# A change to a kernel

A Trainium2 kernel in Tile. Each change is traced through the code before it is run; then its result is given, and at the end why.

## The inputs

From the reference program:

~~~python
D_MODEL = 1024
BATCH = 1
SEQ = 1024
DEPTH = 1
SSM_WIDTH = D_MODEL // 2
SSM_GROUP = 16
SSM_GROUPS = SSM_WIDTH // SSM_GROUP
SSM_STATE = 64
DT_MIN = 0.001
DT_MAX = 0.1
HEAD_DIM = 64
HEADS_PER_GROUP = 4
ATTN_PATTERNS = ((128, 1), (512, 4), (2048, 16))
N_HEADS = HEADS_PER_GROUP * len(ATTN_PATTERNS)
ATTN_WIDTH = N_HEADS * HEAD_DIM
ATTN_OUT_WIDTH = HEADS_PER_GROUP * HEAD_DIM
ROPE_THETA = 10000.0
N_BRANCHES = 2
IN_WIDTH = SSM_WIDTH + 3 * ATTN_WIDTH + N_BRANCHES * D_MODEL
D_FF = -(-8 * D_MODEL // (3 * 256)) * 256
CONV_WIDTH = 3
LN_EPS = 1e-5
NEG_INF = -1e30
DEEPNORM_ALPHA = (2 * DEPTH) ** 0.25
DEEPNORM_BETA = (8 * DEPTH) ** -0.25
kernel_name = "hybrid_s5_dilated_attn_convffn_deepnorm"
~~~

The reference program's inputs, by name, type and shape:

~~~text
x: float32 [1, 1024, 1024]
positions: int32 [1, 1024]
w_in: float32 [1, 1024, 4864]
b_in: float32 [1, 4864]
ssm_lam_re: float32 [1, 2, 32, 64]
ssm_lam_im: float32 [1, 2, 32, 64]
ssm_log_dt: float32 [1, 2, 32]
ssm_b_re: float32 [1, 2, 32, 64, 16]
ssm_b_im: float32 [1, 2, 32, 64, 16]
ssm_c_re: float32 [1, 2, 32, 16, 64]
ssm_c_im: float32 [1, 2, 32, 16, 64]
ssm_d: float32 [1, 512]
w_glu_v: float32 [1, 512, 1024]
w_glu_g: float32 [1, 512, 1024]
w_attn_br: float32 [1, 256, 1024]
w_out: float32 [1, 1024, 1024]
ln1_g: float32 [1, 1024]
ln1_b: float32 [1, 1024]
w_up: float32 [1, 1024, 5632]
conv_w: float32 [1, 3, 5632]
conv_b: float32 [1, 5632]
w_down: float32 [1, 2816, 1024]
ln2_g: float32 [1, 1024]
ln2_b: float32 [1, 1024]
~~~

## The kernel

This version passes the check below. Parts that the changes do not touch are left out, as marked.

~~~python
import math
from contextlib import ExitStack
import numpy as np
import concourse.bass as bass
from concourse import mybir
F32 = mybir.dt.float32
F32R = mybir.dt.float32r
I32 = mybir.dt.int32
AF = mybir.ActivationFunctionType
ALU = mybir.AluOpType
PSUM = bass.MemoryType.PSUM
DRAM = bass.MemoryType.DRAM
P = 128
S = 1024
D = 1024
KT = 8
NG = 32
NST = 64
NCH = 16
SSMW = 512
HD = 64
NFF = 22
ALPHA = 2.0 ** 0.25
EPS = 1e-5
RMAGIC = 12582912.0
NEG = -1e30
TCK = {"schedule_with_timeline_sim": True}
DILS = (1, 4, 16)
LAG = 3
GATES0 = 8
KEEP = 5
def _parts(value, bits, n):
    out, rest = [], value
    for _ in range(n - 1):
        e = math.floor(math.log2(abs(rest))) - bits + 1
        p = math.floor(rest / 2.0 ** e) * 2.0 ** e
        out.append(p)
        rest -= p
    out.append(float(np.float32(rest)))
    return out
PI_PARTS = _parts(math.pi, 8, 4)
TWO_PI_PARTS = [2.0 * p for p in PI_PARTS]
INV_PI = float(np.float32(1.0 / math.pi))
INV_2PI = float(np.float32(0.5 / math.pi))
TWO_PI_DN = float(np.nextafter(np.float32(2.0 * math.pi), np.float32(0)))
if TWO_PI_DN * 0.5 > math.pi:
    TWO_PI_DN = float(np.nextafter(np.float32(TWO_PI_DN), np.float32(0)))
PI_DN = float(np.nextafter(np.float32(math.pi), np.float32(0)))
_OUTS = [((S, D), "float32")]
# ... lines 50 to 67 left out
def prepare(inp):
# ... lines 69 to 77 left out
    def ftiles(m):
        n = m.shape[1] // P
        return c(m.reshape(-1, P, n, P).transpose(2, 1, 0, 3).reshape(n, P, -1))
    o["wq"] = ftiles(w[:, 512:1280])
    o["wk"] = ftiles(w[:, 1280:2048])
# ... lines 83 to 89 left out
    o["lam"] = c(np.tile(np.concatenate(lam, axis=1), (2, 1)))
# ... lines 91 to 107 left out
class K:
    def __init__(self, tc, A, out, dbg=None):
        self.tc, self.nc, self.A, self.out, self.dbg = tc, tc.nc, A, out, dbg or {}
        self.pinned = False
    def pool(self, name, bufs, space=bass.MemoryType.SB, side=None):
        return self.tc.tile_pool(name=name, bufs=bufs, space=space, side=side, reuse_waits="tile")
    def tt(self, out, a, b, op, eng=None):
        (eng or self.nc.vector).tensor_tensor(out, a, b, op)
    def ts(self, out, a, s1, op0, s2=None, op1=None, eng=None):
        e = eng or self.nc.vector
        if op1 is None:
            e.tensor_scalar(out, a, s1, None, op0)
        else:
            e.tensor_scalar(out, a, s1, s2, op0, op1)
    def stt(self, out, a, s, b, op0, op1):
        self.nc.vector.scalar_tensor_tensor(out, a, s, b, op0, op1)
    def act(self, out, a, f, **kw):
        self.nc.scalar.activation(out, a, f, **kw)
    def split(self, raw, hi, lo, lo_eng):
        self.act(hi, raw, AF.Copy)
        lo_eng.tensor_tensor(lo, raw, hi.bitcast(F32), ALU.subtract)
    def load_w(self, src, eng=None, keep=None):
        nc, r = self.nc, self.ring
        raw = r.tile([P, 1024], F32, tag="raw", name="raw")
        nc.sync.dma_start(raw, src)
        if keep:
            self.n_kept = getattr(self, "n_kept", 0) + 1
        hi, lo = ((keep.tile([P, 1024], F32R, name=f"w{t}{self.n_kept}") if keep else r.tile([P, 1024], F32R, tag=t, name=f"w{t}"))
                  for t in ("hi", "lo"))
        self.split(raw, hi, lo, eng or nc.gpsimd)
        return hi, lo
    def mm(self, *args, **kw):
        self.pin(self.nc.tensor.matmul(*args, **kw))
    def transpose(self, out, a):
        self.pin(self.nc.tensor.transpose(out, a, self.ident))
    def pin(self, ins):
        if self.pinned:
            self.tc.keep_in_program_order(ins)
    def mm3_steps(self, ps, terms):
        n = len(terms)
        for i, (ah, al, bh, bl) in enumerate(terms):
            self.mm(ps, ah, bh, start=(i == 0), stop=False)
            yield
            self.mm(ps, ah, bl, start=False, stop=False)
            yield
            self.mm(ps, al, bh, start=False, stop=(i == n - 1))
            yield
    def mm3(self, ps, terms):
        for _ in self.mm3_steps(ps, terms):
            pass
    def rint(self, out, a):
        self.ts(out, a, RMAGIC, ALU.add, RMAGIC, ALU.subtract)
    def run(self, upto="all"):
        tc, nc, A = self.tc, self.nc, self.A
        with ExitStack() as ctx:
            cst = ctx.enter_context(self.pool("cst", 1))
            self.ring = ctx.enter_context(self.pool("ring", 3))
            dram = ctx.enter_context(tc.tile_pool(name="dram", bufs=1, space=DRAM))
            self.gd = [dram.tile([P, S], F32, name=f"gd{i}") for i in range(16)]
            self.qkd = [dram.tile([192, S], F32, name=f"qkd{i}") for i in range(12)]
            self.csd = [dram.tile([P, 256], F32, name=f"csd{i}") for i in range(3)]
            self.vd = [dram.tile([S, 256], F32, name=f"vd{i}") for i in range(3)]
            self.zd = [dram.tile([P, 1024], F32, name=f"zd{i}") for i in range(4)]
            self.hd = [dram.tile([P, D], F32, name=f"hd{i}") for i in range(8)]
            self.kd = [dram.tile([P, 240], F32, name=f"kd{i}") for i in range(8)]
            self.atd = [dram.tile([S, 264], F32, name=f"atd{i}") for i in range(2)]
            cbig = cst.tile([P, 320 + 3 * P], F32, name="cbig")
            self.csm = csm = cst.tile([P, 8], F32, name="csm")
# ... lines 176 to 183 left out
            with ExitStack() as cx:
# ... lines 185 to 188 left out
                for k in range(KT):
                    self.xh.append(xp.tile([P, S], F32R, name=f"xh{k}"))
                    self.xl.append(xp.tile([P, S], F32R, name=f"xl{k}"))
# ... lines 192 to 195 left out
                        self.feature_tile(A["wk"][2 * gi + pr], self.bq[:, 6 + 2 * gi + pr:7 + 2 * gi + pr], self.qkd[6 + 2 * gi + pr])
# ... lines 197 to 202 left out
                def gates():
                    for i in range(GATES0, 16):
                        yield from self.feature_steps(A["wg"][i], self.bg[:, i:i + 1], self.gd[i], i == 15)
                self.attention_phase(atp, gates(), (16 - GATES0) * 48)
            mp = right.enter_context(self.pool("mp", 1, side="right"))
            self.mh = mp.tile([P, KT, S], F32R, name="mh")
            self.ml = mp.tile([P, KT, S], F32R, name="ml")
# ... lines 210 to 212 left out
    def feature_tile(self, *args):
        for _ in self.feature_steps(*args):
            pass
    def feature_steps(self, src, bias, dst, last=False):
# ... lines 217 to 219 left out
        cols = [slice(512 * h, 512 * h + 512) for h in range(2)]
        pss = [self.psg.tile([P, 512], F32, tag="a", name="psg") for _ in range(2)]
# ... lines 222 to 229 left out
        for h in range(2):
            c, ps = cols[h], pss[h]
            yield from steps[h]
            o = self.gsb.tile([P, 512], F32, tag="g", name="gout")
# ... lines 234 to 241 left out
    def v_tiles(self, gi):
# ... lines 243 to 245 left out
        for i in range(0, 8, 2):
            o = self.gsb.tile([P, 2, 256], F32, tag="g", name="vout")
            ps = self.psg.tile([P, 2, 256], F32, tag="a", name="psv")
            for e in range(2):
                c = slice(P * (i + e), P * (i + e) + P)
                self.mm3(ps[:, e], [(self.xh[k][:, c], self.xl[k][:, c], wv[k // 4][0][:, k % 4], wv[k // 4][1][:, k % 4])
                                    for k in range(KT)])
            self.tt(o, ps, self.bv[:, 256 * gi:256 * gi + 256].unsqueeze(1).to_broadcast([P, 2, 256]), ALU.add)
            nc.sync.dma_start(self.vd[gi][P * i:P * i + 2 * P, :].rearrange("(e p) f -> p e f", e=2), o)
    def ssm_phase(self, cs, bp):
        tc, nc, A = self.tc, self.nc, self.A
        co = cs.enter_context(self.pool("co", 1))
        self.utm = co.tile([P, NG, 8, NCH], F32, name="utm")
        wts = {}
        with self.pool("xraw", 1) as xr:
            raws = []
            for q in range(2):
                rw = xr.tile([P, 1024], F32, name=f"rawu{q}")
                raws.append(rw)
                for a in range(4):
                    kt = 4 * q + a
                    c = slice(256 * a, 256 * a + 256)
                    nc.sync.dma_start(rw[:, c], A["wu"][0, q][:, c])
                    rx = xr.tile([P, S], F32, name=f"rawx{kt}")
                    raws.append(rx)
                    if kt == 0:
                        for h in range(2):
                            cc = slice(512 * h, 512 * h + 512)
                            nc.sync.dma_start(rx[:, cc], A["xT"][kt][:, cc])
                    else:
                        nc.sync.dma_start(rx, A["xT"][kt])
            bud = co.tile([P, 2, SSMW], F32, name="bud")
            lam = co.tile([P, 2, 64], F32, name="lam")
            ldt = co.tile([P, 64], F32, name="ldt")
# ... lines 280 to 282 left out
            for q in range(2):
                hi = self.ring.tile([P, 1024], F32R, tag="hi", name="uhi")
                lo = self.ring.tile([P, 1024], F32R, tag="lo", name="ulo")
                wts[0, q] = hi, lo
                for a in range(4):
                    kt = 4 * q + a
                    c = slice(256 * a, 256 * a + 256)
                    nc.vector.tensor_copy(hi[:, c], raws[5 * q][:, c])
                    self.tt(lo[:, c], raws[5 * q][:, c], hi[:, c].bitcast(F32), ALU.subtract)
                    for h in range(2 if kt == 0 else 1):
                        cc = slice(512 * h, 512 * h + 512) if kt == 0 else slice(0, S)
                        self.split(raws[5 * q + 1 + a][:, cc], self.xh[kt][:, cc], self.xl[kt][:, cc], nc.vector)
        nc.sync.dma_start(self.cbig, A["cbig"])
# ... lines 296 to 298 left out
        bqg = bp.tile([P, 28], F32, name="bqg")
        self.bq, self.bg = bqg[:, 0:12], bqg[:, 12:28]
        self.bv = bp.tile([P, 768], F32, name="bvt")
# ... lines 302 to 304 left out
        with self.pool("psu", 4, space=PSUM) as psu:
            def evac(s2, half, ps):
                c = slice(256 * half, 256 * half + 256)
                for j in range(2):
                    self.tt(self.utm[:, 16 * half:16 * half + 16, 2 * s2 + j], ps[:, j].rearrange("p (g c) -> p g c", c=NCH),
                            bub[:, c].rearrange("p (g c) -> p g c", c=NCH), ALU.add)
            def lhs(t, kt, s):
                return t[kt][:, 7 - s::8]
            ps = [psu.tile([P, 2, 256], F32, tag="u", name=f"psu{i}") for i in range(4)]
            for kt in range(8):
                wh, wl = (t.rearrange("p (a n) -> p a n", a=4)[:, kt % 4] for t in wts[0, kt // 4])
                for s in range(8):
                    o = ps[s // 2][:, s % 2]
                    a, b = lhs(self.xh, kt, s), lhs(self.xl, kt, s)
                    st = kt == 0 and s % 2 == 0
                    nc.tensor.matmul(o, a, wh, start=st, stop=False, skip_group_check=True)
                    nc.tensor.matmul(o, a, wl, start=False, stop=False, skip_group_check=True)
# ... lines 322 to 324 left out
            for q in range(2):
                wts[1, q] = self.load_w(A["wu"][1, q])
            for s2 in range(4):
                pt = psu.tile([P, 2, 256], F32, tag="u", name="psu_b")
                for j in range(2):
                    terms = []
                    for kt in range(8):
                        wh, wl = (t.rearrange("p (a n) -> p a n", a=4)[:, kt % 4] for t in wts[1, kt // 4])
                        s = 2 * s2 + j
                        terms.append((lhs(self.xh, kt, s), lhs(self.xl, kt, s), wh, wl))
# ... lines 335 to 341 left out
        for cb in range(4):
            z = self.late.tile([P, 8, P], F32, tag="z", name="z", bufs=1)
# ... lines 344 to 347 left out
            for h in range(2):
                zt = self.late.tile([P, 4, P], F32, tag="zt", name="zt", bufs=1)
                pt = pst.tile([P, 4, P], F32, tag="t", name="psz")
# ... lines 351 to 354 left out
    def coefficients(self, co, lre, lim, ldt):
        ts, tt, stt = self.ts, self.tt, self.stt
        nc = self.nc
        n_ = [0]
        def t(shape=(P, 64), dt=F32):
            n_[0] += 1
            return self.tmp.tile(list(shape), dt, tag=f"c{n_[0]}", name=f"c{n_[0]}")
        self.tmpx = self.pool("ctmp", 1, side="right")
        self.tmp = self.tmpx.__enter__()
        def exp_parts(x0, lo, hi, need_e, need_m1):
            x, n, r, p, em = t(), t(), t(), t(), t()
            ts(x, x0, lo, ALU.max, hi, ALU.min)
            ts(n, x, 1.4426950408889634, ALU.mult)
            self.rint(n, n)
            stt(r, n, -0.693359375, x, ALU.mult, ALU.add)
            stt(r, n, 2.12194440e-4, r, ALU.mult, ALU.add)
            ts(p, r, 1.0 / 362880.0, ALU.mult)
            for k in (40320.0, 5040.0, 720.0, 120.0, 24.0, 6.0):
                stt(p, p, 1.0 / k, r, ALU.add, ALU.mult)
            stt(p, p, 0.5, r, ALU.add, ALU.mult)
            tt(em, p, r, ALU.mult)
            tt(em, em, r, ALU.add)
            n1, s1, s2 = t(), t(), t()
            ii = t(dt=I32)
            ts(n1, n, -126.0, ALU.max, 127.0, ALU.min)
            tt(n, n, n1, ALU.subtract)
            ts(n, n, -126.0, ALU.max, 127.0, ALU.min)
            for src, dst in ((n1, s1), (n, s2)):
                ts(dst, src, 127.0, ALU.add, 8388608.0, ALU.mult)
                nc.vector.tensor_copy(ii, dst)
                nc.vector.tensor_copy(dst, ii.bitcast(F32))
            e = m1 = None
            if need_e:
                e = t()
                stt(e, em, 1.0, s1, ALU.add, ALU.mult)
                tt(e, e, s2, ALU.mult)
            if need_m1:
# ... lines 392 to 406 left out
        self.rho = co.tile([P, 64], F32, name="rho")
        nc.vector.tensor_copy(self.rho, e8)
        n, r, r2, e, d = t(), t(), t(), t(), t()
        ts(n, y, INV_PI, ALU.mult)
        self.rint(n, n)
        stt(r, n, -PI_PARTS[0], y, ALU.mult, ALU.add)
        stt(r, n, -PI_PARTS[1], r, ALU.mult, ALU.add)
        rl = t()
        nc.vector.memset(rl, 0.0)
# ... lines 416 to 430 left out
        for k in (13, 11, 9, 7, 5, 3):
            sg = 1.0 if (k // 2) % 2 == 0 else -1.0
            stt(sn, sn, sg / f(k), r2, ALU.add, ALU.mult)
        stt(sn, sn, 1.0, r, ALU.add, ALU.mult)
        ts(cn, r2, 1.0 / f(16), ALU.mult)
        for k in (14, 12, 10, 8, 6, 4, 2):
            sg = 1.0 if (k // 2) % 2 == 0 else -1.0
            stt(cn, cn, sg / f(k), r2, ALU.add, ALU.mult)
        ts(cn, cn, 1.0, ALU.add)
        s2, cx, am1, ar, ai = t(), t(), t(), t(), t()
        stt(s2, sn, 2.0, sn, ALU.mult, ALU.mult)
        ts(cx, s2, -1.0, ALU.mult, 1.0, ALU.add)
        tt(am1, em1, cx, ALU.mult)
        tt(am1, am1, s2, ALU.subtract)
        ts(ar, am1, 1.0, ALU.add)
        stt(ai, sn, 2.0, cn, ALU.mult, ALU.mult)
        tt(ai, ai, ex, ALU.mult)
        den, kr, ki, q = t(), t(), t(), t()
# ... lines 449 to 460 left out
        self.fh = fh = co.tile([P, 64], F32, name="fh")
        self.fl = fl = co.tile([P, 64], F32, name="fl")
        ts(fh, r, INV_PI, ALU.mult)
        ts(fh, fh, 192.0, ALU.add, 192.0, ALU.subtract)
        for part in PI_PARTS:
            stt(r, fh, -part, r, ALU.mult, ALU.add)
        tt(r, r, rl, ALU.add)
        ts(fl, r, INV_PI, ALU.mult)
        for z in (fh, fl):
            ts(z[:, 32:64], z[:, 32:64], -1.0, ALU.mult)
        self.pk = [co.tile([P, 8, 64], F32, name=f"pk{i}") for i in range(2)]
        self.pq = [co.tile([P, 9, 64], F32, name=f"pq{i}") for i in range(2)]
        up, dn = slice(0, 64), slice(64, 128)
        a0, b0 = self.pk[0][:, 0], self.pk[1][:, 0]
        nc.vector.tensor_copy(a0[up], kr[up])
# ... lines 476 to 490 left out
        self.rotary_tables(t)
        self.tmpx.__exit__(None, None, None)
    def rotary_tables(self, t):
        nc, ts = self.nc, self.ts
# ... lines 495 to 502 left out
        for part in TWO_PI_PARTS:
            self.stt(an, nn, -part, an, ALU.mult, ALU.add)
        ts(an, an, PI_DN, ALU.min, -PI_DN, ALU.max)
        for i, z in ((1, -1.0), (2, 1.0)):
            sn = t(q)
# ... lines 508 to 513 left out
    def ssm_u8(self, b, blk, pst, dsk):
        nc = self.nc
        pt = pst.tile([P, 4, P], F32, tag="t", name="psu8")
        for g in range(4):
            nc.tensor.transpose(pt[:, g], self.utm[:, 4 * b + g].rearrange("p s c -> p (s c)"), self.ident)
        u8 = self.late.tile([P, 4, P], F32, tag="u8", name="u8")
        self.act(u8, pt, AF.Copy)
        du = self.late.tile([P, 4, 8, NCH], F32, tag="du", name="du")
        dv = dsk[:, 64 * b:64 * b + 64].rearrange("p (g c) -> p g c", g=4).unsqueeze(2).to_broadcast([P, 4, 8, NCH])
        nc.gpsimd.tensor_tensor(du, self.utm[:, 4 * b:4 * b + 4], dv, ALU.mult)
        return u8, du
    def ssm_block(self, b, blk, pst, pss, psy, u8, du, zv):
        nc, tt, ts = self.nc, self.tt, self.ts
        gp = nc.gpsimd
        up, dn = slice(0, 64), slice(64, 128)
        sgn = self.csm[:, 2:3]
        bc = blk.tile([P, 4, 2, 4, NCH], F32, tag="bc", name="bc")
        for h in range(2):
            nc.scalar.dma_start(bc[64 * h:64 * h + 64].rearrange("p a d g c -> p (a d g c)"), self.A["bc"][b])
        X, CA, XB = {}, {}, {}
        for d in range(2):
            c0 = 32 * d + 4 * b
            cols = slice(c0, c0 + 4)
            def outer(pw, vec, m, rev):
                v = pw[:, ::-1] if rev else pw
                v = v[:, 0:m, cols].rearrange("p l g -> p g l").unsqueeze(3)
                w = bc[:, vec, d].unsqueeze(2)
                return v.to_broadcast([P, 4, m, NCH]), w.to_broadcast([P, 4, m, NCH])
            for which, m, pw, v1, v2 in ((0, 8, self.pk, 0, 1), (1, 9, self.pq, 2, 3)):
                o = (self.late if which else blk).tile([P, 4, m, NCH], F32, tag=f"X{which}{d}", name=f"X{which}{d}", bufs=1 + which)
                q = blk.tile([P, 4, 9, NCH], F32, tag="Xq", name="Xq", bufs=1)[:, :, 0:m]
# ... lines 545 to 554 left out
            xb = blk.tile([P, 4, 2, NCH], F32, tag=f"XB{d}", name=f"XB{d}", bufs=1)
# ... lines 556 to 558 left out
        pk = pst.tile([P, 4, P], F32, tag="t", name="psk")
# ... lines 560 to 564 left out
        kp = blk.tile([P, 240], F32, tag="kp", name="kp", bufs=1)
# ... lines 566 to 569 left out
        M = self.late.tile([P, 4, P], F32, tag="M", name="M")
# ... lines 571 to 574 left out
        for d in range(2):
            pt = pst.tile([P, 4, P], F32, tag="t", name="pst")
            for g in range(4):
                nc.tensor.transpose(pt[:, g], X[d][:, g].rearrange("p a c -> p (a c)"), self.ident)
            win[d] = blk.tile([P, 4, P], F32, tag=f"win{d}", name=f"win{d}", bufs=1)
            self.act(win[d], pt, AF.Copy)
        st = {}
        for d in range(2):
            c0 = 32 * d + 4 * b
            k8 = self.k8.unsqueeze(1).to_broadcast([P, 4, P])
            fh = self.fh[:, c0:c0 + 4].unsqueeze(2).to_broadcast([P, 4, P])
            fl = self.fl[:, c0:c0 + 4].unsqueeze(2).to_broadcast([P, 4, P])
            th = blk.tile([P, 4, P], F32, tag="th", name="th", bufs=1)
            t2 = blk.tile([P, 4, P], F32, tag="t2", name="t2", bufs=1)
            SS = blk.tile([P, 4, P], F32, tag="SS", name="SS")
# ... lines 590 to 597 left out
            CC = blk.tile([P, 4, P], F32, tag="CC", name="CC")
# ... lines 599 to 601 left out
            ps = pss.tile([P, 4, P], F32, tag="s", name="pss")
            for g in range(4):
                nc.tensor.matmul(ps[:, g], win[d][:, g], u8[:, g], start=True, stop=True)
            w1 = blk.tile([P, 4, P], F32, tag="w1", name="w1")
            w2 = blk.tile([P, 4, P], F32, tag="w2", name="w2")
# ... lines 607 to 611 left out
            for g in range(4):
                rho = self.rho[:, c0 + g:c0 + g + 1].to_broadcast([P, P])
                v = slice(None, None, -1) if d else slice(None)
                nc.vector.tensor_tensor_scan(w[:, g, v], rho, w1[:, g, v], 0.0, ALU.mult, ALU.add)
            tt(w2[up], w[dn], SS[dn], ALU.mult)
            tt(w2[dn], w[up], SS[up], ALU.mult)
            (nc.vector if b == 7 else gp).tensor_tensor(w1, w1, CC, ALU.mult)
            sr = self.late.tile([P, 4, P + 2], F32, tag=f"sr{d}", name=f"sr{d}", bufs=1)
# ... lines 620 to 623 left out
        py = psy.tile([P, 4, P], F32, tag="y", name="psy")
# ... lines 625 to 632 left out
    def attention_phase(self, atp, filler, n_filler):
        tc, nc, A, tt = self.tc, self.nc, self.A, self.tt
        gp = nc.gpsimd
        self.at = atp.tile([P, 2, S], F32, name="at")
        with ExitStack() as cx:
            ac = cx.enter_context(self.pool("ac", 1))
            rp = cx.enter_context(self.pool("rp", 6))
            qp = cx.enter_context(self.pool("qp", 2))
            wk = cx.enter_context(self.pool("awk", 2))
            w3 = cx.enter_context(self.pool("aw3", 3))
            pss = cx.enter_context(self.pool("psS", 2, space=PSUM))
            psp = cx.enter_context(self.pool("psP", 2, space=PSUM))
            pso = cx.enter_context(self.pool("psO", 2, space=PSUM))
            COS = ac.tile([P, S], F32, name="cos")
            SIN = ac.tile([P, S], F32, name="sin")
# ... lines 648 to 651 left out
            def prepare_group(gi):
                d = min(DILS[gi], 8)
                ns = S // d
                roped = {}
                for which, off in (("k", 6), ("q", 0)):
                    ro = qp.tile([P, 2, S], F32, tag=which, name=which)
                    for pr in range(2):
                        src = self.qkd[off + 2 * gi + pr]
                        src = src.rearrange("(h r) t -> h r t", h=2)
                        for z in range(2):
                            c = slice(512 * z, 512 * z + 512)
                            qb = rp.tile([P, 512], F32, tag="qb", name="qb")
                            nc.sync.dma_start(qb, src[:, 0:64, c])
                            qs = rp.tile([P, 512], F32, tag="qb", name="qs")
# ... lines 666 to 672 left out
                vt = qp.tile([P, 9, 256], F32, tag="v", name="v")
# ... lines 674 to 688 left out
            for t in range(n_units + 5):
                if t < n_units:
                    gi, i, u = 2 - t // 16, t % 16 // 2, t % 2
                    if t % 16 == 6 and gi > 0:
                        with tc.issue_after(self.rope_load):
                            groups[gi - 1] = prepare_group(gi - 1)
                    if u == 0:
                        st = w3.tile([P, 264], F32, tag="st", name="st")
                        po = pso.tile([P, 4, HD], F32, tag="o", name="pso")
                    parts[t] = self.attend(gi, i, u, groups[gi], st, po, wk, w3, pss, psp)
                for b in (t, t - 1, t - 2, t - 4):
                    if b in parts and next(parts[b], "end") == "end":
                        del parts[b]
                while done < (t + 1) * n_filler // (n_units + 4) and next(filler, "end") != "end":
                    done += 1
            for _ in filler:
                pass
            self.pinned = False
    def attend(self, gi, i, u, group, st, po, wk, w3, pss, psp):
# ... lines 708 to 711 left out
        if d == 1:
            lo, hi = max(0, q0 - 64), min(S, q0 + 192)
            m0 = 64 + lo - (q0 - 64)
            mask = self.band[:, m0:m0 + hi - lo]
# ... lines 716 to 730 left out
        n = hi - lo
        r = slice(64 * u, 64 * u + 64)
        ps = pss.tile([P, 2, 256], F32, tag="S", name="psS")
        for e in range(2):
            self.mm(ps[:, e, 0:n], q[r, e, q0:q0 + P], k[r, e, lo:hi], start=True, stop=True,
                             skip_group_check=True)
        sm = wk.tile([P, 2, 256], F32, tag="sm", name="sm", bufs=3)
        nm = w3.tile([P, 2], F32, tag="nm", name="nm")
# ... lines 739 to 748 left out
        pp = psp.tile([P, 2, 2, P], F32, tag="p", name="psp")
        pt = w3.tile([P, 2, 2, P], F32, tag="pt", name="pt")
        for e in range(2):
            for ci, (c0, cn, _) in enumerate(chunks):
                self.transpose(pp[0:cn, ci, e], sm[:, e, c0:c0 + cn])
        ranges = ([(slice(0, len(chunks)), chunks[0][1])] if len({cn for _, cn, _ in chunks}) == 1 else
                  [(slice(ci, ci + 1), cn) for ci, (_, cn, _) in enumerate(chunks)])
        for cs, cn in ranges:
            if u == 0:
# ... lines 758 to 761 left out
        for e in range(2):
            h = u + 2 * e
            for ci, (c0, cn, vi) in enumerate(chunks):
                self.mm(po[:, h], pt[0:cn, ci, e], vt[0:cn, vi, HD * h:HD * h + HD],
                                 start=(ci == 0), stop=(ci == len(chunks) - 1), skip_group_check=True)
        if u == 0:
            return
        if d != 1:
            self.act(st[:, 0:256], po.rearrange("p h e -> p (h e)"), AF.Copy)
            dst = self.atd[gi - 1]
            if d == 4:
# ... lines 773 to 777 left out
        else:
            acc = self.combine(i, st, po, wk, w3)
            yield
            self.attention_out(i, acc, psp)
    def combine(self, i, st, po, wk, w3):
        nc, tt = self.nc, self.tt
        scale = HD ** -0.5
        og = wk.tile([P, 2, 264], F32, tag="og", name="og", bufs=1)
        for g in range(2):
            nc.sync.dma_start(og[:, g], self.atd[g][P * i:P * i + P, :])
        mx = w3.tile([P, 4], F32, tag="mx", name="mx")
        tt(mx, st[:, 256:260], og[:, 0, 256:260], ALU.max)
        tt(mx, mx, og[:, 1, 256:260], ALU.max)
        e = w3.tile([P, 3, 4], F32, tag="e", name="e")
        dn = w3.tile([P, 3, 4], F32, tag="dn", name="dn")
# ... lines 793 to 803 left out
        acc = wk.tile([P, 4, HD], F32, tag="acc", name="acc", bufs=1)
        t2 = wk.tile([P, 4, HD], F32, tag="acc2", name="acc2", bufs=1)
        def w(g):
            return e[:, g].unsqueeze(2).to_broadcast([P, 4, HD])
        tt(acc, po, w(0), ALU.mult)
        for g in (1, 2):
            tt(t2, src[g][:, 0:256].rearrange("p (h e) -> p h e", h=4), w(g), ALU.mult)
            tt(acc, acc, t2, ALU.add)
        return acc
    def attention_out(self, i, acc, psp):
        ps = psp.tile([P, 512], F32, tag="p", name="psat")
        for j in range(2):
            self.transpose(ps[:, P * j:P * j + P], acc[:, 2 * j:2 * j + 2].rearrange("p h e -> p (h e)"))
        c = slice(P * i, P * i + P)
        v = ps[:, 0:256].rearrange("p (j t) -> p j t", j=2)
        self.act(self.at[:, :, c], v, AF.Copy)
    def layer_norm(self, r, g, b, wk, done, cols=(slice(0, 512), slice(512, 1024))):
        nc = self.nc
        st = wk.tile([P, 4, 6], F32, tag="bst", name="bst")
        n = len(cols)
        for h, c in enumerate(cols):
            nc.vector.bn_stats(st[:, h], r[:, c])
        mv = wk.tile([P, 2], F32, tag="mv", name="mv")
        nc.vector.bn_aggr(mv, st[:, 0:n])
        sd = wk.tile([P, 1], F32, tag="sd", name="sd")
        self.act(sd, mv[:, 1:2], AF.Sqrt, bias=self.csm[:, 5:6])
        nc.vector.reciprocal(sd, sd)
        for h in range(2):
            c = slice(512 * h, 512 * h + 512)
            self.stt(r[:, c], r[:, c], mv[:, 0:1], g[:, c], ALU.subtract, ALU.mult)
            self.stt(r[:, c], r[:, c], sd, b[:, c], ALU.mult, ALU.add)
            done(h, c)
    def mix_phase(self):
        nc, A, tt = self.nc, self.A, self.tt
        with ExitStack() as cx:
# ... lines 839 to 841 left out
            zp = cx.enter_context(self.pool("zp", 2))
            wk = cx.enter_context(self.pool("gwk", 2))
            pa = cx.enter_context(self.pool("pa", 3, space=PSUM, side="right"))
            zh, zl = [], []
            for cb in range(4):
                zh.append(zt.tile([P, S], F32R, name=f"zh{cb}"))
                zl.append(zt.tile([P, S], F32R, name=f"zl{cb}"))
            ath = zt.tile([P, 2, S], F32R, name="ath")
            atl = zt.tile([P, 2, S], F32R, name="atl")
            first = self.load_w(A["wglu"][0])
            zi = []
            for cb in range(4):
                zi.append((zp if cb % 2 == 0 else self.ring).tile([P, S], F32, tag="zi" if cb % 2 == 0 else "raw", name="zi"))
                nc.sync.dma_start(zi[cb], self.zd[cb])
            for h in range(2):
                for cb in range(4):
# ... lines 858 to 861 left out
                    else:
                        self.act(a, v, AF.Copy)
                    tt(b, v, a.bitcast(F32), ALU.subtract, nc.gpsimd if cb % 2 else None)
            sp, ab = {}, {}
            def glu(j):
                wh, wl = first if j == 0 else self.load_w(A["wglu"][j])
                wh, wl = (t.rearrange("p (k f) -> p k f", k=8) for t in (wh, wl))
                for h in range(2):
                    c = slice(512 * h, 512 * h + 512)
                    sg = wk.tile([P, 512], F32, tag="sg", name="sg", bufs=3)
                    nc.sync.dma_start(sg, self.gd[j][:, c])
                    self.act(sg, sg, AF.Sigmoid)
                    ps = {}
                    for m in (1, 0):
                        ps[m] = self.psg.tile([P, 512], F32, tag="a", name=f"psv{m}")
                        self.mm3(ps[m], [(wh[:, 4 * m + k], wl[:, 4 * m + k], zh[k][:, c], zl[k][:, c]) for k in range(4)])
                    gg = wk.tile([P, 512], F32, tag="gg", name="gg")
                    self.act(gg, ps[1], AF.Sigmoid)
                    tt(gg, ps[0], gg, ALU.mult)
                    sp[j, h] = spp.tile([P, 512], F32, tag="sp", name="sp")
                    nc.gpsimd.tensor_tensor(sp[j, h], gg, sg, ALU.mult)
            def mix(j):
                if j % 4 == 0:
                    raw = self.ring.tile([P, 1024], F32, tag="raw", name="abr")
                    nc.sync.dma_start(raw, A["wab"][j // 4])
                    ah = abp.tile([P, 4, 2, P], F32R, name="abh")
                    al = abp.tile([P, 4, 2, P], F32R, name="abl")
                    self.split(raw, ah.rearrange("p a b f -> p (a b f)"), al.rearrange("p a b f -> p (a b f)"), nc.gpsimd)
                    ab[0] = ah, al
                if j == 0:
                    for h in range(2):
                        c = slice(512 * h, 512 * h + 512)
                        self.split(self.at[:, :, c], ath[:, :, c], atl[:, :, c], nc.vector)
                ah, al = ab[0]
                for h in range(2):
                    c = slice(512 * h, 512 * h + 512)
                    ga = wk.tile([P, 512], F32, tag="ga", name="ga", bufs=3)
                    nc.sync.dma_start(ga, self.gd[8 + j][:, c])
                    self.act(ga, ga, AF.Sigmoid)
                    pb = pa.tile([P, 512], F32, tag="a", name="psab")
                    self.mm3(pb, [(ah[:, j % 4, k], al[:, j % 4, k], ath[:, k, c], atl[:, k, c]) for k in range(2)])
                    tt(ga, pb, ga, ALU.mult)
                    nc.gpsimd.tensor_tensor(ga, ga, sp[j, h], ALU.add)
                    self.split(ga, self.mh[:, j, c], self.ml[:, j, c], nc.vector)
            for j in range(KT + LAG):
                if j < KT:
                    glu(j)
                if j >= LAG:
                    mix(j - LAG)
    def ffn(self, right):
        tc, nc, A, tt = self.tc, self.nc, self.A, self.tt
        mh, ml = self.mh, self.ml
        with ExitStack() as ch:
            chh = ExitStack()
            hp = chh.enter_context(self.pool("hp", 1))
            hh = hp.tile([P, KT, S], F32R, name="hh")
            hl = hp.tile([P, KT, S], F32R, name="hl")
            with ExitStack() as cx:
                wk = cx.enter_context(self.pool("owk", 4))
                lw = cx.enter_context(self.pool("lw", 1))
                pt = cx.enter_context(self.pool("ptr", 2, space=PSUM))
                po = [cx.enter_context(self.pool(f"po{z}", 1, space=PSUM)) for z in range(6)]
                bank = {0: 0, 1: 2, 2: 4, 3: 0, 4: 2, 5: 4, 6: 0, 7: 2}
                gb = lw.tile([P, 2, D], F32, name="lngb")
                for z in range(2):
                    nc.sync.dma_start(gb[:, z], A["ln"][z:z + 1].partition_broadcast(P))
                for tiles in ((0, 1, 2), (3, 4, 5), (6, 7)):
                    ps = {(i, n): po[bank[i] + n].tile([P, 512], F32, tag="o", name="pso") for i in tiles for n in range(2)}
                    w = {}
                    for k, i in self.order(KT, tiles):
                        if k not in w:
                            w[k] = self.load_w(A["wo"][k], nc.vector if k % 4 == 3 else None)
                        self.mm_rows(ps, i, k, KT, mh[:, k, P * i:P * i + P], ml[:, k, P * i:P * i + P], w[k])
                    for i in tiles:
                        r = wk.tile([P, D], F32, tag="r", name="r")
                        nc.sync.dma_start(r, A["x"][P * i:P * i + P, :])
                        for n in range(2):
                            c = slice(512 * n, 512 * n + 512)
                            self.stt(r[:, c], r[:, c], ALPHA, ps[i, n], ALU.mult, ALU.add)
                        def transposed(q, c):
                            nc.sync.dma_start(self.hd[i][:, c], r[:, c])
                            tr = pt.tile([P, 4, P], F32, tag="t", name="ptr")
                            for j in range(4):
                                k = 4 * q + j
                                nc.tensor.transpose(tr[:, j], r[:, P * k:P * k + P], self.ident)
                            v = [m[:, 4 * q:4 * q + 4, P * i:P * i + P] for m in (hh, hl)]
                            self.act(v[0], tr, AF.Copy)
                            tt(v[1], tr, v[0].bitcast(F32), ALU.subtract)
                        self.layer_norm(r, gb[:, 0], gb[:, 1], wk, transposed)
            right.close()
            gp_ = ch.enter_context(self.pool("gpool", 1, side="right"))
            G = gp_.tile([P, NFF, S], F32, name="G")
            with ExitStack() as cu:
                wk = cu.enter_context(self.pool("uwk", 2))
                cwp = cu.enter_context(self.pool("cwp", 1))
                pu = [cu.enter_context(self.pool(f"pu{z}", 1, space=PSUM)) for z in range(4)]
                cw = cwp.tile([P, NFF * 8], F32, name="cwt")
                nc.scalar.dma_start(cw, A["cw"])
                for j in range(NFF):
                    ws, ps, cv = [], [], []
                    for m in range(2):
                        wh, wl = self.load_w(A["wup"][j, m])
                        ws.append([t.rearrange("p (k f) -> p k f", k=KT) for t in (wh, wl)])
                        ps.append(pu[(3, 1, 2, 0)[(2 * j + m) % 4]].tile([P, S], F32, tag="u", name="psup"))
                    for h in range(2):
                        c = slice(512 * h, 512 * h + 512)
                        for m in range(2):
                            wh, wl = ws[m]
                            self.mm3(ps[m][:, c], [(wh[:, k], wl[:, k], hh[:, k, c], hl[:, k, c]) for k in range(KT)])
                    for m in range(2):
                        w0 = 8 * j + 4 * m
                        y = wk.tile([P, S], F32, tag=f"cv{m}", name="cv")
                        self.act(y, ps[m], AF.Identity, scale=cw[:, w0 + 1:w0 + 2], bias=cw[:, w0 + 3:w0 + 4])
                        self.stt(y[:, 1:S], ps[m][:, 0:S - 1], cw[:, w0:w0 + 1], y[:, 1:S], ALU.mult, ALU.add)
                        self.stt(y[:, 0:S - 1], ps[m][:, 1:S], cw[:, w0 + 2:w0 + 3], y[:, 0:S - 1], ALU.mult, ALU.add)
                        cv.append(y)
                    self.act(cv[0], cv[0], AF.Gelu)
                    tt(G[:, j], cv[0], cv[1], ALU.mult)
            chh.close()
            with ExitStack() as cd:
                wk = cd.enter_context(self.pool("dwk", 2))
                lw = cd.enter_context(self.pool("lw2", 1))
                po = [cd.enter_context(self.pool(f"po{z}", 1, space=PSUM)) for z in range(8)]
                gb = lw.tile([P, 2, D], F32, name="lngb2")
                for z in range(2):
                    nc.sync.dma_start(gb[:, z], A["ln"][2 + z:3 + z].partition_broadcast(P))
                bank = {0: 0, 1: 6, 2: 2, 3: 4, 4: 0, 5: 6, 6: 2, 7: 4}
                kept = {}
                for tiles in ((0, 1, 2), (3, 4, 5), (6, 7)):
                    ps = {(i, n): po[bank[i] + n].tile([P, 512], F32, tag="o", name="pso2") for i in tiles for n in range(2)}
                    wd = P * len(tiles)
                    t0 = P * tiles[0]
                    w = {}
                    def operands(k):
                        if k in w:
                            return w[k]
                        if k < NFF - KEEP:
                            wts = self.load_w(A["wd"][k], nc.vector if len(tiles) == 2 and k % 3 == 2 else None)
                        else:
                            if k not in kept:
                                kept[k] = self.load_w(A["wd"][k], None, lw)
                            wts = kept[k]
                        if k == 0 and t0 == 0:
                            a = self.ring.tile([P, 384], F32R, tag="hi", name="ghi0")
                            b = self.ring.tile([P, 384], F32R, tag="lo", name="glo0")
                        else:
                            a = wk.tile([P, 384], F32R, tag="ghi", name="ghi", bufs=KEEP + 1)
                            b = wk.tile([P, 384], F32R, tag="glo", name="glo", bufs=KEEP + 1)
                        self.split(G[:, k, t0:t0 + wd], a[:, 0:wd], b[:, 0:wd], nc.vector)
                        w[k] = wts, a, b
                        return w[k]
                    def rows(i, k, cols=(slice(0, 512), slice(512, 1024))):
                        wts, a, b = operands(k)
                        c = slice(P * (i - tiles[0]), P * (i - tiles[0]) + P)
                        self.mm_rows(ps, i, k, NFF, a[:, c], b[:, c], wts, cols)
                    end = range(NFF - KEEP, NFF)
                    for k, i in self.order(NFF - KEEP, tiles, KEEP):
                        rows(i, k)
                    for i in tiles:
                        cut = (0, 512, 768, 1024) if i == 7 else (0, 512, 1024)
                        cols = [slice(c0, c1) for c0, c1 in zip(cut, cut[1:])]
                        if i == 7:
                            for c in cols:
                                for k in end:
                                    rows(i, k, (c,))
                        else:
                            for k in end:
                                rows(i, k)
                        r = wk.tile([P, D], F32, tag="r2", name="r2")
                        nc.sync.dma_start(r, self.hd[i])
                        for c in cols:
                            self.stt(r[:, c], r[:, c], ALPHA, ps[i, c.start // 512][:, c.start % 512:(c.stop - 1) % 512 + 1], ALU.mult, ALU.add)
                        def store(h, c):
                            nc.sync.dma_start(self.out[P * i:P * i + P, c], r[:, c])
                        self.layer_norm(r, gb[:, 0], gb[:, 1], wk, store, cols)
    @staticmethod
    def order(n, tiles, after=0):
        for k0 in range(0, n, 2):
            ks = range(k0, min(k0 + 2, n))
            if k0 == 0 or (k0 + 2 >= n and not after):
                yield from ((k, i) for i in tiles for k in ks)
            else:
                yield from ((k, i) for k in ks for i in tiles)
    def mm_rows(self, ps, i, k, n, ah, al, w, cols=(slice(0, 512), slice(512, 1024))):
        mm = self.nc.tensor.matmul
        for c in cols:
            o = ps[i, c.start // 512][:, c.start % 512:(c.stop - 1) % 512 + 1]
            mm(o, ah, w[0][:, c], start=(k == 0), stop=False, skip_group_check=True)
            mm(o, ah, w[1][:, c], start=False, stop=False, skip_group_check=True)
            mm(o, al, w[0][:, c], start=False, stop=(k == n - 1), skip_group_check=True)
def kernel(**inputs):
    import concourse.bacc as bacc
    import concourse.tile as tile
    from concourse.bass_utils import run_bass_kernel_spmd
    arrays = prepare(inputs)
    nc = bacc.Bacc("TRN2", target_bir_lowering=False, num_devices=1)
    A = {n: nc.dram_tensor(n, a.shape, mybir.dt.from_np(a.dtype), kind="ExternalInput").ap() for n, a in arrays.items()}
    shape, dtype = _OUTS[0]
    out = nc.dram_tensor("out_0_dram", shape, mybir.dt.from_np(np.dtype(dtype)), kind="ExternalOutput").ap()
# ... lines 1061 to 1065 left out
~~~

## The check

Each version is built for the chip and then run in the instruction-level simulator with its race detector on. The run must end, and the outputs must be finite and agree with the reference within bounds. A version can fail by a data race, a semaphore race, a deadlock, NaN or inf, wrong values, a read of memory that it has not written, or a refusal by the build. The simulator fills memory that was never written with NaN and refuses most reads of bytes that still belong to an earlier tile. Tile gives a tile its slot at its first write; tiles of one tag take their slots in the order in which the code first writes them, while other ready work may be reordered; a deadlock over slots is found when the kernel is built. The race detector takes semaphore waits and drains, with what follows from them, as order. Queue order serves between TensorE's matmuls and transposes, except in the row-tile case below; on another engine it does not order a compute instruction's write after an earlier compute instruction's read, whatever the distance. It also counts as data races, when nothing orders them, two engines on one PSUM bank and 32-partition quadrant, reads included; two matmuls from different row tiles of one tiling mode into one bank and quadrant; and two Pool instructions in which different Q7 cores both read or both write the same 16 partitions, the cores being counted from each operand's start partition. A wait on an engine's compute instruction covers its earlier compute instructions. Most reads of SBUF or PSUM bytes last written under another tensor's name are refused, padding included.

## Change 1, to the kernel above

~~~diff
--- before.py
+++ after.py
@@ -926,18 +926,18 @@
                 for z in range(2):
                     nc.sync.dma_start(gb[:, z], A["ln"][z:z + 1].partition_broadcast(P))
                 for tiles in ((0, 1, 2), (3, 4, 5), (6, 7)):
-                    ps = {(i, n): po[bank[i] + n].tile([P, 512], F32, tag="o", name="pso") for i in tiles for n in range(2)}
+                    halves = [slice(0, 512), slice(512, 1024)]
+                    ps = {(i, c.start): po[bank[i] + n].tile([P, 512], F32, tag="o", name="pso") for i in tiles for n, c in enumerate(halves)}
                     w = {}
                     for k, i in self.order(KT, tiles):
                         if k not in w:
                             w[k] = self.load_w(A["wo"][k], nc.vector if k % 4 == 3 else None)
-                        self.mm_rows(ps, i, k, KT, mh[:, k, P * i:P * i + P], ml[:, k, P * i:P * i + P], w[k])
+                        self.mm_rows(ps, i, k, KT, mh[:, k, P * i:P * i + P], ml[:, k, P * i:P * i + P], w[k], halves)
                     for i in tiles:
                         r = wk.tile([P, D], F32, tag="r", name="r")
                         nc.sync.dma_start(r, A["x"][P * i:P * i + P, :])
-                        for n in range(2):
-                            c = slice(512 * n, 512 * n + 512)
-                            self.stt(r[:, c], r[:, c], ALPHA, ps[i, n], ALU.mult, ALU.add)
+                        for c in halves:
+                            self.stt(r[:, c], r[:, c], ALPHA, ps[i, c.start], ALU.mult, ALU.add)
                         def transposed(q, c):
                             nc.sync.dma_start(self.hd[i][:, c], r[:, c])
                             tr = pt.tile([P, 4, P], F32, tag="t", name="ptr")
@@ -988,19 +988,26 @@
                 bank = {0: 0, 1: 6, 2: 2, 3: 4, 4: 0, 5: 6, 6: 2, 7: 4}
                 kept = {}
                 for tiles in ((0, 1, 2), (3, 4, 5), (6, 7)):
-                    ps = {(i, n): po[bank[i] + n].tile([P, 512], F32, tag="o", name="pso2") for i in tiles for n in range(2)}
+                    cut = {i: (0, 512, 768, 1024) if i == 7 else (0, 512, 1024) for i in tiles}
+                    cut = {i: [slice(c0, c1) for c0, c1 in zip(z, z[1:])] for i, z in cut.items()}
+                    banks = {i: (4, 5, 0) if i == 7 else (bank[i], bank[i] + 1) for i in tiles}
+                    ps = {(i, c.start): po[n].tile([P, 512], F32, tag="o", name="pso2")[:, 0:c.stop - c.start]
+                          for i in tiles for c, n in zip(cut[i], banks[i])}
                     wd = P * len(tiles)
                     t0 = P * tiles[0]
-                    w = {}
+                    w, wts = {}, {}
                     def operands(k):
                         if k in w:
                             return w[k]
-                        if k < NFF - KEEP:
-                            wts = self.load_w(A["wd"][k], nc.vector if len(tiles) == 2 and k % 3 == 2 else None)
-                        else:
-                            if k not in kept:
-                                kept[k] = self.load_w(A["wd"][k], None, lw)
-                            wts = kept[k]
+                        for z in range(k, min(k + 3, NFF)):
+                            if z in wts:
+                                continue
+                            if z < NFF - KEEP:
+                                wts[z] = self.load_w(A["wd"][z], nc.vector if len(tiles) == 2 and z % 3 == 2 else None)
+                            else:
+                                if z not in kept:
+                                    kept[z] = self.load_w(A["wd"][z], None, lw)
+                                wts[z] = kept[z]
                         if k == 0 and t0 == 0:
                             a = self.ring.tile([P, 384], F32R, tag="hi", name="ghi0")
                             b = self.ring.tile([P, 384], F32R, tag="lo", name="glo0")
@@ -1008,20 +1015,18 @@
                             a = wk.tile([P, 384], F32R, tag="ghi", name="ghi", bufs=KEEP + 1)
                             b = wk.tile([P, 384], F32R, tag="glo", name="glo", bufs=KEEP + 1)
                         self.split(G[:, k, t0:t0 + wd], a[:, 0:wd], b[:, 0:wd], nc.vector)
-                        w[k] = wts, a, b
+                        w[k] = wts[k], a, b
                         return w[k]
-                    def rows(i, k, cols=(slice(0, 512), slice(512, 1024))):
-                        wts, a, b = operands(k)
+                    def rows(i, k, cols=None):
+                        wk_, a, b = operands(k)
                         c = slice(P * (i - tiles[0]), P * (i - tiles[0]) + P)
-                        self.mm_rows(ps, i, k, NFF, a[:, c], b[:, c], wts, cols)
+                        self.mm_rows(ps, i, k, NFF, a[:, c], b[:, c], wk_, cols or cut[i])
                     end = range(NFF - KEEP, NFF)
                     for k, i in self.order(NFF - KEEP, tiles, KEEP):
                         rows(i, k)
                     for i in tiles:
-                        cut = (0, 512, 768, 1024) if i == 7 else (0, 512, 1024)
-                        cols = [slice(c0, c1) for c0, c1 in zip(cut, cut[1:])]
                         if i == 7:
-                            for c in cols:
+                            for c in cut[i]:
                                 for k in end:
                                     rows(i, k, (c,))
                         else:
@@ -1029,11 +1034,11 @@
                                 rows(i, k)
                         r = wk.tile([P, D], F32, tag="r2", name="r2")
                         nc.sync.dma_start(r, self.hd[i])
-                        for c in cols:
-                            self.stt(r[:, c], r[:, c], ALPHA, ps[i, c.start // 512][:, c.start % 512:(c.stop - 1) % 512 + 1], ALU.mult, ALU.add)
+                        for c in cut[i]:
+                            self.stt(r[:, c], r[:, c], ALPHA, ps[i, c.start], ALU.mult, ALU.add)
                         def store(h, c):
                             nc.sync.dma_start(self.out[P * i:P * i + P, c], r[:, c])
-                        self.layer_norm(r, gb[:, 0], gb[:, 1], wk, store, cols)
+                        self.layer_norm(r, gb[:, 0], gb[:, 1], wk, store, cut[i])
     @staticmethod
     def order(n, tiles, after=0):
         for k0 in range(0, n, 2):
@@ -1042,10 +1047,10 @@
                 yield from ((k, i) for i in tiles for k in ks)
             else:
                 yield from ((k, i) for k in ks for i in tiles)
-    def mm_rows(self, ps, i, k, n, ah, al, w, cols=(slice(0, 512), slice(512, 1024))):
+    def mm_rows(self, ps, i, k, n, ah, al, w, cols):
         mm = self.nc.tensor.matmul
         for c in cols:
-            o = ps[i, c.start // 512][:, c.start % 512:(c.stop - 1) % 512 + 1]
+            o = ps[i, c.start]
             mm(o, ah, w[0][:, c], start=(k == 0), stop=False, skip_group_check=True)
             mm(o, ah, w[1][:, c], start=False, stop=False, skip_group_check=True)
             mm(o, al, w[0][:, c], start=False, stop=(k == n - 1), skip_group_check=True)
~~~

### Trace

1. The diff, hunk by hunk.
 - Output projection in `ffn`: `halves` is introduced, and `ps` is keyed by `(i, c.start)` instead of `(i, n)`. It uses the same six single-slot pools `po0`..`po5`. `mm_rows` receives `halves`.
 - Down projection setup: `cut` becomes a dict per row tile, and `banks` gives row tile 7 three banks, `(4, 5, 0)`. Each `ps` entry is a tile sliced to the width of its column range, and `w, wts = {}, {}`.
 - `operands(k)`: a loop over `range(k, min(k + 3, NFF))` loads weights ahead. It touches the `raw`, `hi` and `lo` tags of `ring` (3 slots each) and the kept tiles in `lw`.
 - `rows`: the default columns come from `cut[i]`, and a local `wk_` is added.
 - Tail: `cut[i]` replaces `cols` in the residual add and in the layer norm.
 - `mm_rows`: `o = ps[i, c.start]`, and `cols` is now required.

2. Output projection keys. `halves` starts at 0 and 512, so the keys are (i,0) and (i,512). `enumerate` puts them in `po[bank[i]]` and `po[bank[i] + 1]`. For tiles (0,1,2) these are banks 0,1 / 2,3 / 4,5; for (6,7), 0,1 / 2,3. The placement matches the old one. The residual add reads `ps[i, c.start]` with the same `c`, each a full 512-column tile. A whole tile as operand, without a slice, already appears in `tt(gg, ps[0], gg, ALU.mult)`. The call passes `halves`, so the lost default is supplied. This hunk closes.

3. Down projection banks. Is any bank claimed by two live groups? First trip: row tiles 0, 1, 2 take 0,1 / 6,7 / 2,3. Second trip: 3, 4, 5 take 4,5 / 0,1 / 6,7. Last trip: 6 takes 2,3 and 7 takes 4,5,0. Within each trip the banks are distinct. In the last trip po4 and po5 succeed row tile 3, and po0 succeeds row tile 4. Each pool has one slot, so the new tile waits for the older one's readers, whose residual adds depend on no later trip. No cycle here.

4. Zero regions for row tile 7. With `cut` used from k=0, three matmul groups carry `start=(k == 0)`: columns 0:512, 512:768 and 768:1024. The Trainium skill's PSUM page says a first matmul clears the written-bits of the whole 2 KiB bank on the quadrants it writes. Two 256-column groups in one bank would therefore disturb each other. Are they in one bank? `zip(cut[i], banks[i])` sends them to po5 and po0, so each start flag clears only its own bank. The output `[:, 0:256]` and moving operand `w[0][:, 768:1024]` agree at 256 columns. The values are kept.

5. Names and the tail. `cut[7]` holds three slices starting at 0, 512 and 768, which are all keys of `ps`. `layer_norm` gets three ranges, and `st` has 4 rows. `wts` is an outer dict and is only subscripted in `operands`, so it does not become an unbound local. `z` is reused as a comprehension variable, in its own scope. Indices also hold: at k=15, z runs 15, 16, 17, so `kept[17]` is loaded; at k=21 only 21. The build does not stop on a name here.

6. Slots on the first trip, k=0 and t0=0. `order(17, (0,1,2), 5)` starts with `(k, i) for i in tiles for k in ks`: (0,0), (1,0), (0,1), (1,1), (0,2), (1,2). The first call is `operands(0)`. The z loop calls `load_w` for z=0, 1 and 2 with no `keep`. Each makes `r.tile([P, 1024], F32R, tag=t, ...)` in tags `hi` and `lo`, with both written in `split`. The ring is `self.pool("ring", 3)`, so wd0, wd1 and wd2 take all three `hi` slots and all three `lo` slots. Any up-projection tile still holding one is released earlier by its own matmuls, and that frees nothing beyond these three.

7. What comes next in the same call: `a = self.ring.tile([P, 384], F32R, tag="hi", name="ghi0")` and `b = ... tag="lo", name="glo0"`. These are the fourth tiles of their tags since the trip began. First writes within a tag go in code order, so `ghi0` is written after wd0, wd1 and wd2 have their slots, and it needs one of them back. Previously the call loaded only wd0 before `ghi0`, leaving wd1 as the third tile. The question is whether any of the three can be released without `ghi0`.

8. wd0's `hi`: its readers are the matmuls of k=0 for row tiles 0, 1 and 2, `mm(o, ah, w[0][:, c], ...)`, with `ah = a[:, c]`, which is `ghi0`. They cannot run before `ghi0` is written. wd0 is not released.

9. wd1's `hi`: its readers are the k=1 matmuls, with `a` from `wk` tag `ghi`. That operand is available on its own. But these accumulate with `start=False` into the same `ps[i, c.start]` that the k=0 matmuls write, and they are later in the code for each i: (0,0) precedes (1,0). The dependence on the earlier write of the same PSUM tile holds them behind k=0, which needs `ghi0`. wd2's matmuls write the same tiles later still. So none of the three `hi` slots can be freed, and `ghi0` waits on readers that wait on `ghi0`. The `lo` tag closes the same loop: `glo0` is read by `mm(o, al, ...)`, with `al` from `b`.

10. Could the scheduler give `ghi0` a slot before wd2? Only by writing it ahead of wd2's `hi`. Within one tag, first writes follow the code's order, and the loop writes wd2's pair before `a` is created. Reordering other ready work does not help. The cycle is therefore independent of the schedule.

11. Other trips. In trip two, `t0` is 384, so `a` comes from `wk`, and the ring carries only weights. `operands(1)` asks for wd3 while wd0 is held until (0,4) and (0,5). Those matmuls need wd0 and the already made activations, not wd3, so the slot comes back. Middle trips, such as k=8 loading wd10, behave alike. `wk` holds 6 slots of `ghi`; five are wanted for the held end rows, the same demand as before. Only the first trip jams.

12. Weighing. The keys, banks, start flags and ranges close. Omitted lines of `ffn`, if any, do not touch the tag count shown in `operands`. The one fault is the fourth tile of a three-slot tag, waiting for weights whose every matmul sits behind that very tile. It is certain on every schedule and would be met while the slots are assigned, so the forecast is a deadlock found at build time.

Verdict before the run: it deadlocks (chance of passing: 3 in 100).

### Result

The version deadlocked.

~~~text
DeadlockException: Deadlock detected!
Tile r2_11438 (needed by I-11439, InstDMACopy from kernel.py::1036) is waiting for a slot of tag 'r2' (without tag= or offset=, a tile's tag is its name) of pool 'dwk' (bufs=2); all of that tag's slots are held by r2_11342, r2_11390.
Tile ghi0_10804 (needed by I-10806, InstActivation from kernel.py::125) is waiting for a slot of tag 'hi' of pool 'ring' (bufs=3); all of that tag's slots are held by whi_10788, whi_10794, whi_10800.
Tile ghi_11000 (needed by I-11002, InstActivation from kernel.py::125) is waiting for a slot of tag 'ghi' (without tag= or offset=, a tile's tag is its name) of pool 'dwk' (bufs=6); all of that tag's slots are held by ghi_10820, ghi_10860, ghi_10888, ghi_10916, ghi_10944, ghi_10972.
Tile raw_10910 (needed by I-10911, InstDMACopy from kernel.py::132) is waiting for a slot of tag 'raw' (without tag= or offset=, a tile's tag is its name) of pool 'ring' (bufs=3); all of that tag's slots are held by raw_10814, raw_10854, raw_10882.
If the tiles on a line above must be live at the same time, raise bufs= for their tag or give some of them another tag.
  line 1066, in kernel: with tile.TileContext(nc, **TCK) as tc:
~~~

## Trying a fix

Steps 6 to 9 found it: ghi0_10804 waits for tag 'hi' of 'ring' (bufs=3), held by whi_10788, whi_10794 and whi_10800, which are wd0, wd1 and wd2. The first call must leave one slot pair; shortening only its lookahead does that.

~~~diff
--- before.py
+++ after.py
@@ -1000,5 +1000,5 @@
                         if k in w:
                             return w[k]
-                        for z in range(k, min(k + 3, NFF)):
+                        for z in range(k, min(k + (2 if k == 0 and t0 == 0 else 3), NFF)):
                             if z in wts:
                                 continue
~~~

The first call now writes wd0, wd1 and `ghi0`, three tiles of each ring tag. `operands(1)` asks for wd2 and wd3, which wait, but the k=0 and k=1 matmuls need neither, since their second activation pair comes from `wk`. Later trips keep three weights, and their early matmuls free wd0. No space is added. The remaining risk is a second fault in the new bank map, hidden so far by the build failure. Chance of passing: 91 in 100.

The patched version passed the check.

The run confirms that the patch cures the fault in the check, without running on a chip. It gives up wd2's early load in the first trip's first call; later calls keep the range `k` to `k + 2`, which is two rows ahead. The forecast's "three tiles of each ring tag" is false for `raw`, which gets two there. Of the slot pair that the first call "must leave", the cycle needed only the `hi` slot; the hindsight below says why. The key, bank and range hunks passed together with this one; no run proves any of them alone.

## Why change 1 failed

The rule, from The check, is that tiles of one tag are first written in code order; the code gives `ring` its slot count. A prefetch deadlocks when it fills every slot of a tag before an operand, taken from that same tag, of the first matmul that could free one. Before the change, `operands(0)` loaded a single row ahead of `ghi0`, so the operand always found a slot.

On a chip. The build stops while the instructions are being ordered, so no program exists and nothing reaches a chip.

The trace in hindsight. Steps 6 to 8 and 10, and step 9 for the `hi` tag, hold and decided the case. Step 9's last sentence, that the `lo` tag closes the same loop, is false: wd0's `lo` is read only by `mm(o, ah, w[1][:, c], ...)`, which needs `ghi0` but not `glo0`, so `lo` makes no cycle of its own, and the message names no wait on it. Step 7's statement that wd1 was the third tile before the change also holds. Step 11's claim that only the first trip jams could not be settled by the failing build; the patched version bears it out, since it keeps the change's three-row range, the current row and two ahead, in the later trips, and from k=1 on in the first, and passes.

To carry over. When a prefetch loop is lengthened, count every tile that shares its tag up to the first consumer, including one-off borrowers such as `ghi0`, and check that some held tile can be released without the tile still waiting.
